# A change to a kernel

A Trainium2 kernel in Tile for eight cores. Each change is traced through the code before it is run; then its result is given, and at the end why.

## The inputs

From the reference program:

~~~python
D_MODEL = 1024
BATCH = 1
SEQ = 1024
DEPTH = 1
HEAD_DIM = 64
CONV_HEADS = 4
ATTN_HEADS = 8
SGU_HEADS = 4
CONV_W = CONV_HEADS * HEAD_DIM
ATTN_W = ATTN_HEADS * HEAD_DIM
SGU_W = SGU_HEADS * HEAD_DIM
D_MIX = CONV_W + ATTN_W + SGU_W
D_IN_PROJ = 3 * CONV_W + 3 * ATTN_W + 2 * SGU_W
CONV_WIDTH = 3
Q_BLOCK = 128
CHUNK = 128
D_FF = 4 * D_MODEL
PLE_DIM = 256
EPS = 1e-6
kernel_name = "hybrid_conv_stickbreak_sgu_block"
_drawn_inputs = setup_float32
def setup_float32(seed: int = 0) -> dict:
    key = jax.random.key(0)
    ks = jax.random.split(key, 17)
    def nrm(k, shape, scale):
        return jax.random.normal(k, shape, jnp.float32) * scale
    def gain(k, shape):
        return 1.0 + 0.05 * jax.random.normal(k, shape, jnp.float32)
    return {
        "x": nrm(ks[0], (BATCH, SEQ, D_MODEL), 1.0),
        "p": nrm(ks[1], (DEPTH, BATCH, SEQ, PLE_DIM), 1.0),
        "norm1_g": gain(ks[2], (DEPTH, D_MODEL)),
        "w_in": nrm(ks[3], (DEPTH, D_MODEL, D_IN_PROJ), D_MODEL ** -0.5),
        "conv_w": nrm(ks[4], (DEPTH, CONV_WIDTH, CONV_W), CONV_WIDTH ** -0.5),
        "q_norm_g": gain(ks[5], (DEPTH, HEAD_DIM)),
        "k_norm_g": gain(ks[6], (DEPTH, HEAD_DIM)),
        "sgu_norm_g": gain(ks[7], (DEPTH, SGU_W)),
        "sgu_w": nrm(ks[8], (DEPTH, SGU_HEADS, CHUNK, CHUNK), CHUNK ** -0.5),
        "sgu_b": gain(ks[9], (DEPTH, SGU_HEADS, CHUNK)),
        "w_out": nrm(ks[10], (DEPTH, D_MIX, D_MODEL), D_MIX ** -0.5),
        "norm2_g": gain(ks[11], (DEPTH, D_MODEL)),
        "w_ff1": nrm(ks[12], (DEPTH, D_MODEL, D_FF), D_MODEL ** -0.5),
        "w_ff2": nrm(ks[13], (DEPTH, D_FF, D_MODEL), D_FF ** -0.5),
        "norm3_g": gain(ks[14], (DEPTH, D_MODEL)),
        "w_ple_gate": nrm(ks[15], (DEPTH, D_MODEL, D_MODEL), D_MODEL ** -0.5),
        "w_ple_proj": nrm(ks[16], (DEPTH, PLE_DIM, D_MODEL), PLE_DIM ** -0.5),
    }
def setup_float32(seed=0):
    import zlib
    import numpy as np
    out = dict(_drawn_inputs(seed))
    spreads = {}
    factors = {'q_norm_g': 5.839, 'k_norm_g': 5.822, 'sgu_norm_g': 5.89, 'sgu_b': 4.35, 'norm3_g': 35.417}
    for name, (base, spread) in spreads.items():
        noise = np.random.default_rng([zlib.crc32(name.encode()), seed]).standard_normal(out[name].shape)
        drawn = base * np.exp(spread * noise) if base else spread * noise
        out[name] = __import__('jax').numpy.asarray(drawn.astype(out[name].dtype))
    for name, factor in factors.items():
        out[name] = (out[name] * factor).astype(out[name].dtype)
    return out
def setup_inputs():
    return {k: jnp.asarray(v).astype(jnp.bfloat16) for k, v in setup_float32(0).items()}
~~~

## The kernel

This version passes the check below.

~~~python
from concourse import mybir
import concourse.bass as bass
BF = mybir.dt.bfloat16
F32 = mybir.dt.float32
F16 = mybir.dt.float16
AF = mybir.ActivationFunctionType
OP = mybir.AluOpType
AX = mybir.AxisListType
ET = mybir.EngineType
ALL = ("core_a", "core_b", "hbm")
G8 = [list(range(8))]
EPS = 1e-6
MASKV = -16384.0
PAD = 16
CS = [32, 64, 32]
CO = [0, 32, 96]
def input_shard_spec():
    return {
        "p": (None, None, ALL, None),
        "w_ff1": (None, None, ALL),
        "w_ff2": (None, ALL, None),
    }
def kernel(tc, ins, outs):
    nc = tc.nc
    with tc.sbuf_pool(name="sb", bufs=1) as sb, tc.psum_pool(name="psp", bufs=3) as psp, \
            tc.sbuf_pool(name="wk", bufs=2) as wk, \
            tc.manual_schedule(engines={ET.PE, ET.Activation, ET.DVE, ET.Pool, ET.SP}):
        _body(tc, nc, ins, outs, sb, psp, wk)
def _body(tc, nc, ins, outs, sb, psp, wk):
    PE, ACT, DVE, POOL, SP = nc.tensor, nc.scalar, nc.vector, nc.gpsimd, nc.sync
    x = ins["x"][0]
    w_in = ins["w_in"][0]
    out = outs[0][0]
    def psA(dt=F32):
        return psp.tile([128, 512 if dt == F32 else 1024], dt, name="pA", tag="A", bufs=3)
    def psB(dt=F32):
        return psp.tile([128, 512 if dt == F32 else 1024], dt, name="pB", tag="B", bufs=3)
    def psC(dt=F32):
        return psp.tile([128, 512 if dt == F32 else 1024], dt, name="pC", tag="C", bufs=2)
    xT = sb.tile([128, 8, PAD + 1024], BF, name="xT", tag="XT")
    w_qkv = sb.tile([128, 8, 192], BF, name="w_qkv")
    ga = sb.tile([8, 128], BF, name="ga")
    gb = sb.tile([24, 128], BF, name="gb")
    qg = sb.tile([64, 1], BF, name="qg")
    kg = sb.tile([64, 1], BF, name="kg")
    warm = sb.tile([128, 512], BF, name="warm")
    DVE.memset(warm[:], 0.0)
    mhalf = sb.tile([128, 6], F32, name="mhalf")
    POOL.memset(mhalf[:], -0.5)
    ident = sb.tile([128, 128], BF, name="ident")
    POOL.memset(ident[:], 0.0)
    POOL.affine_select(out=ident[:], in_=ident[:], compare_op=OP.not_equal, fill=1.0, base=0, pattern=[[-1, 128]], channel_multiplier=1)
    for g in range(4):
        SP.dma_start_transpose(out=xT[:, :, PAD + g * 256:PAD + (g + 1) * 256], in_=x[g * 256:(g + 1) * 256, :])
    pid_a = ACT.partition_id()
    POOL.dma_start(out=ga[:], in_=ins["norm1_g"][0].rearrange("(k p) -> k p", p=128))
    for j, base in enumerate((768, 1280, 1792)):
        ACT.dma_start(
            out=w_qkv[:, :, j * 64:(j + 1) * 64],
            in_=w_in[:, bass.ds(pid_a * 64 + base, 64)].rearrange("(k p) c -> p k c", p=128),
        )
    POOL.dma_start(out=qg[:], in_=ins["q_norm_g"].rearrange("o d -> d o"), allow_slow_non_contiguous=True)
    POOL.dma_start(out=kg[:], in_=ins["k_norm_g"].rearrange("o d -> d o"), allow_slow_non_contiguous=True)
    dumm = sb.tile([128, 4], F32, name="dumm")
    ACT.activation(dumm[:, 0:1], mhalf[:, 0:1], AF.Softplus)
    wsgu = sb.tile([128, 8, 512], BF, name="wsgu", tag="SG")
    SP.dma_start(out=wsgu[:], in_=w_in[:, 2304:2816].rearrange("(k p) c -> p k c", p=128))
    ws = sb.tile([128, 4, 128], BF, name="ws")
    SP.dma_start(out=ws[:], in_=ins["sgu_w"][0].rearrange("g t s -> t g s"))
    wconv = sb.tile([128, 8, 768], BF, name="wconv", tag="CV")
    SP.dma_start(out=wconv[:], in_=w_in[:, 0:768].rearrange("(k p) c -> p k c", p=128))
    SP.dma_start(out=gb[0:8, :], in_=ins["norm2_g"][0].rearrange("(k p) -> k p", p=128))
    SP.dma_start(out=gb[8:16, :], in_=ins["norm3_g"][0].rearrange("(k p) -> k p", p=128))
    SP.dma_start(out=gb[16:18, :], in_=ins["sgu_norm_g"][0].rearrange("(k p) -> k p", p=128))
    SP.dma_start(out=gb[18:24, :], in_=ins["conv_w"][0].rearrange("j (c p) -> (j c) p", p=128))
    bb = sb.tile([128, 2, 128], BF, name="bb")
    for g in range(4):
        SP.dma_start(out=bb[(g % 2) * 64:(g % 2) * 64 + 64, g // 2, :], in_=ins["sgu_b"][0][g, :].partition_broadcast(64))
    w_out = sb.tile([128, 8, 1024], BF, name="w_out", tag="WO")
    SP.dma_start(out=w_out[:], in_=ins["w_out"][0].rearrange("(k p) c -> p k c", p=128))
    w1 = sb.tile([128, 8, 512], BF, name="w1")
    SP.dma_start(out=w1[:], in_=ins["w_ff1"][0].rearrange("(k p) c -> p k c", p=128))
    POOL.memset(xT[:, :, 0:PAD], 0.0)
    ident16 = sb.tile([128, 128], F16, name="ident16")
    POOL.tensor_copy(ident16[:], ident[:])
    usuf = sb.tile([128, 128], BF, name="usuf")
    maskneg = sb.tile([128, 128], BF, name="maskneg")
    ones = sb.tile([128, 128], BF, name="ones")
    ones32 = sb.tile([128, 128], F32, name="ones32")
    ident32 = sb.tile([128, 128], F32, name="ident32")
    POOL.memset(ones[:], 1.0)
    POOL.memset(usuf[:], 1.0)
    POOL.affine_select(out=usuf[:], in_=usuf[:], compare_op=OP.is_gt, fill=0.0, base=0, pattern=[[-1, 128]], channel_multiplier=1)
    POOL.memset(maskneg[:], MASKV)
    POOL.affine_select(out=maskneg[:], in_=maskneg[:], compare_op=OP.is_ge, fill=0.0, base=0, pattern=[[-1, 128]], channel_multiplier=1)
    POOL.memset(ones32[:], 1.0)
    POOL.tensor_copy(ident32[:], ident[:])
    rstd9 = sb.tile([128, 9], F32, name="rstd9")
    POOL.memset(rstd9[:, 0:1], 1.0)
    pid_v = DVE.partition_id()
    def WARM(n, alloc=psA):
        wp = alloc()
        for _ in range(n):
            PE.matmul(wp[:], warm[:, 0:128], warm[:], start=True, stop=True)
    WARM(15)
    g1f = sb.tile([128, 8], F32, name="g1f")
    gbf = sb.tile([128, 24], F32, name="gbf")
    g2f, g3f, sgf = gbf[:, 0:8], gbf[:, 8:16], gbf[:, 16:18]
    cwf = gbf[:, 18:24].rearrange("p (j c) -> p c j", c=2)
    qgf = sb.tile([64, 1], F32, name="qgf")
    kgf = sb.tile([64, 1], F32, name="kgf")
    t6 = sb.tile([128, 8, 3], F32, name="t6")
    r6 = sb.tile([128, 8, 3], F32, name="r6")
    c1k = sb.tile([128, 1], BF, name="c1k")
    DVE.memset(c1k[:], 1.0 / 1024)
    xsq = sb.tile([128, 4, 8, 256], BF, name="xsq", tag="X")
    vd = sb.tile([128, 8, 2, 64], BF, name="vd")
    qT = sb.tile([128, 1024], F16, name="qT")
    kT = sb.tile([128, 1024], F16, name="kT")
    DVE.memset(qT[64:128, :], 0.0)
    DVE.memset(kT[64:128, :], 0.0)
    def GA():
        t = psC(BF)
        PE.transpose(t[:, 0:8], ga[:], ident[0:8, 0:8])
        DVE.tensor_copy(g1f[:], t[:, 0:8])
        for k in range(8):
            if k % 3 == 2:
                ACT.activation(w_qkv[:, k], w_qkv[:, k], AF.Copy, scale=g1f[:, k:k + 1])
            else:
                DVE.tensor_scalar(w_qkv[:, k], w_qkv[:, k], g1f[:, k:k + 1], None, OP.mult)
    def SQv(g):
        sl = slice(PAD + g * 256, PAD + (g + 1) * 256)
        DVE.tensor_tensor(xsq[:, g, 0:5], xT[:, 0:5, sl], xT[:, 0:5, sl], OP.mult)
    def SQa(g):
        sl = slice(PAD + g * 256, PAD + (g + 1) * 256)
        ACT.activation(xsq[:, g, 5:8], xT[:, 5:8, sl], AF.Square)
    st = psC()
    def ST(g):
        for ii in range(2):
            for k in range(8):
                PE.matmul(st[:, 2 * g + ii:2 * g + ii + 1], xsq[:, g, k, ii * 128:(ii + 1) * 128], c1k[:], start=(k == 0), stop=(k == 7), skip_group_check=True)
    pairs = {}
    def Q(g, parts=(0, 1)):
        if 0 in parts:
            pairs[g] = psB()
        qv = pairs[g][:, 0:384].rearrange("p (i c) -> p i c", i=2)
        for ii in parts:
            i = 2 * g + ii
            for k in range(8):
                PE.matmul(qv[:, ii, :], xT[:, k, PAD + i * 128:PAD + (i + 1) * 128], w_qkv[:, k, :], start=(k == 0), stop=(k == 7))
    qns = {}
    sqs = {}
    def NaA(g):
        qv = pairs[g][:, 0:384].rearrange("p (i c) -> p i c", i=2)
        sqs[g] = wk.tile([128, 2, 128], F32, name="sq")
        ACT.activation(sqs[g][:], qv[:, :, 0:128], AF.Square)
    def NaB(g):
        i0, i1 = 2 * g, 2 * g + 2
        DVE.tensor_scalar(t6[:, i0:i1, 2], st[:, i0:i1], EPS, None, OP.add)
        qs = wk.tile([128, 2, 2], F32, name="qs")
        DVE.tensor_reduce(qs[:], sqs[g][:].rearrange("p i (a d) -> p i a d", a=2), AX.X, OP.add)
        eq = wk.tile([128, 2], F32, name="eq")
        DVE.tensor_scalar(eq[:], t6[:, i0:i1, 2], EPS, None, OP.mult)
        DVE.scalar_tensor_tensor(t6[:, i0:i1, 0:2], qs[:], 1.0 / 64, eq[:].unsqueeze(2).to_broadcast([128, 2, 2]), OP.mult, OP.add)
        POOL.tensor_tensor(r6[:, i0:i1], t6[:, i0:i1], mhalf[:].rearrange("p (a b) -> p a b", a=2), OP.pow)
    def Na(g):
        NaA(g)
        NaB(g)
    def Nb(g):
        qv = pairs[g][:, 0:384].rearrange("p (i c) -> p i c", i=2)
        i0, i1 = 2 * g, 2 * g + 2
        qn = wk.tile([128, 2, 128], F16, name="qn")
        DVE.tensor_tensor(qn[:].rearrange("p i (a d) -> p i a d", a=2), qv[:, :, 0:128].rearrange("p i (a d) -> p i a d", a=2),
                          r6[:, i0:i1, 0:2].unsqueeze(3).to_broadcast([128, 2, 2, 64]), OP.mult)
        qns[g] = qn
    def VD(g):
        qv = pairs[g][:, 0:384].rearrange("p (i c) -> p i c", i=2)
        if g > 0:
            DVE.tensor_tensor(vd[:, 2 * g:2 * g + 2], qv[:, :, 128:192].unsqueeze(2).to_broadcast([128, 2, 2, 64]),
                              r6[:, 2 * g:2 * g + 2, 2:3].unsqueeze(3).to_broadcast([128, 2, 2, 64]), OP.mult)
            return
        for ii in range(2):
            i = 2 * g + ii
            ACT.activation(vd[:, i], qv[:, ii, 128:192].unsqueeze(1).to_broadcast([128, 2, 64]), AF.Copy, scale=r6[:, i, 2:3])
    def TQ(g):
        tq = psC(F16)
        for ii in range(2):
            PE.transpose(tq[:, ii * 128:(ii + 1) * 128], qns[g][:, ii, :], ident16[:])
        sl = slice(g * 256, (g + 1) * 256)
        DVE.tensor_scalar(qT[0:64, sl], tq[0:64, 0:256], qgf[:], None, OP.mult)
        ACT.activation(kT[0:64, sl], tq[64:128, 0:256], AF.Copy, scale=kgf[:])
    spall = sb.tile([128, 4608], BF, name="spall", tag="SPL")
    lball = sb.tile([128, 4608], BF, name="lball", tag="LBL")
    order = []
    pos = 0
    for hf in range(2):
        for j in reversed(range(4 * (hf + 1))):
            t0 = max(128 * j, 512 * hf)
            n = 512 * (hf + 1) - t0
            order.append((hf, j, t0, n, pos))
            pos += n
    sums = {}
    zs = {}
    def Z(ix, alloc=None):
        hf, j, t0, n, ps0 = order[ix]
        diag = t0 == 128 * j
        z = (alloc or psA)()
        PE.matmul(z[:, 0:n], kT[:, j * 128:(j + 1) * 128], qT[:, t0:t0 + n], start=True, stop=not diag, skip_group_check=True)
        if diag:
            PE.matmul(z[:, 0:128], ident[:], maskneg[:], start=False, stop=True, skip_group_check=True)
        ACT.activation(spall[:, ps0:ps0 + n], z[:, 0:n], AF.Softplus)
        if alloc is None:
            ACT.activation(lball[:, ps0:ps0 + n], z[:, 0:n], AF.Softplus, scale=-1.0)
        else:
            ACT.activation(z[:, 0:n], z[:, 0:n], AF.Softplus, scale=-1.0)
            zs[ix] = z
    def SUMS(ix):
        hf, j, t0, n, ps0 = order[ix]
        if j == 0:
            return
        off = t0 - 512 * hf
        mine = spall[:, ps0:ps0 + n]
        top = 4 * (hf + 1) - 1
        if j == top:
            sums[ix + 1] = (mine, off)
            return
        pt, poff = sums[ix]
        S = sb.tile([128, n], BF, name=f"S{ix}")
        if poff > off:
            DVE.tensor_copy(S[:, 0:poff - off], mine[:, 0:poff - off])
        DVE.tensor_tensor(S[:, poff - off:n], mine[:, poff - off:n], pt, OP.add)
        sums[ix + 1] = (S[:], off)
    Ps = {}
    def P(ix, alloc=None):
        hf, j, t0, n, ps0 = order[ix]
        off = t0 - 512 * hf
        top = j == 4 * (hf + 1) - 1
        p = zs[ix] if alloc is None else alloc()
        PE.matmul(p[:, 0:n], usuf[:], spall[:, ps0:ps0 + n], start=alloc is not None, stop=False, skip_group_check=True)
        if alloc is not None:
            PE.matmul(p[:, 0:n], ident[:], lball[:, ps0:ps0 + n], start=False, stop=top, skip_group_check=True)
        if not top:
            pt, poff = sums[ix]
            PE.matmul(p[:, poff - off:n], ones[:], pt, start=False, stop=True, skip_group_check=True)
        Ps[ix] = p
    oT = sb.tile([128, 8, 128], BF, name="oT")
    os_ = {}
    ws_ = {}
    def E(ix):
        hf, j, t0, n, ps0 = order[ix]
        w = wk.tile([128, 512], BF, name="wt", bufs=5)
        ACT.activation(w[:, 0:n], Ps[ix][:, 0:n], AF.Exp, scale=-1.0)
        ws_[ix] = w
    def O(ix):
        hf, j, t0, n, ps0 = order[ix]
        off = t0 - 512 * hf
        if hf not in os_:
            os_[hf] = psC()
            first = True
        else:
            first = False
        PE.matmul(os_[hf][:, off:512], vd[:, j].rearrange("p a d -> p (a d)"), ws_[ix][:, 0:n], start=first, stop=j == 4 * (hf + 1) - 1, skip_group_check=True)
    def OC(hf, a, b):
        DVE.tensor_copy(oT[:, hf * 4 + a:hf * 4 + b, :], os_[hf][:, a * 128:b * 128].rearrange("p (r t) -> p r t", r=b - a))
    SQv(0)
    SQa(0)
    GA()
    SQv(1)
    SQa(1)
    ST(0)
    Q(0)
    Na(0)
    ST(1)
    Q(1)
    SQv(2)
    SQa(2)
    DVE.tensor_scalar(qgf[:], qg[:], 0.125, None, OP.mult)
    DVE.tensor_copy(kgf[:], kg[:])
    Na(1)
    ST(2)
    Q(2)
    Nb(0)
    SQa(3)
    SQv(3)
    VD(0)
    TQ(0)
    Nb(1)
    Q(3, (0,))
    NaA(2)
    TQ(1)
    NaB(2)
    Q(3, (1,))
    NaA(3)
    Z(0)
    ST(3)
    Z(1)
    NaB(3)
    Z(2)
    Nb(2)
    SUMS(0)
    Z(3)
    TQ(2)
    WARM(3, psC)
    Nb(3)
    VD(1)
    TQ(3)
    VD(2)
    VD(3)
    Z(4)
    DVE.tensor_copy(rstd9[:, 1:9], r6[:, :, 2])
    rs2 = sb.tile([128, 2], F32, name="rs2")
    DVE.tensor_copy(rs2[:], rstd9[:, bass.ds(pid_v, 2)])
    dg = sb.tile([128, 130], F32, name="dg")
    DVE.tensor_scalar(dg[:, 0:2], ident32[:, 126:128], rs2[:, 0:1], None, OP.mult)
    DVE.tensor_scalar(dg[:, 2:130], ident32[:], rs2[:, 1:2], None, OP.mult)
    xg = sb.tile([128, 8, 130], BF, name="xg")
    DVE.tensor_tensor(xg[:], xT[:, :, bass.ds(pid_v * 128 + (PAD - 2), 130)], g1f[:].unsqueeze(2).to_broadcast([128, 8, 130]), OP.mult)
    SUMS(1)
    SUMS(2)
    SUMS(4)
    Z(5)
    Z(6, psB)
    Z(7, psB)
    Z(8, psB)
    Rp = psC()
    PE.matmul(Rp[:, 0:130], ones32[:], dg[:], start=True, stop=True)
    R = sb.tile([128, 130], F32, name="R")
    DVE.tensor_copy(R[:], Rp[:, 0:130])
    Z(9, psA)
    Z(10, psA)
    Z(11, psA)
    pv = psC()
    for k in range(8):
        PE.matmul(pv[:, 0:256], xg[:, k, 2:130], wsgu[:, k, 256:512], start=(k == 0), stop=(k == 7))
    SUMS(5)
    cv = sb.tile([128, 256], F32, name="cv")
    DVE.tensor_scalar(cv[:], pv[:, 0:256], rs2[:, 1:2], None, OP.mult)
    P(6)
    SUMS(6)
    hn = sb.tile([128, 8, 130], BF, name="hn")
    DVE.tensor_tensor(hn[:], xg[:], R[:].unsqueeze(1).to_broadcast([128, 8, 130]), OP.mult)
    pu = psC()
    for c in range(2):
        for k in range(8):
            PE.matmul(pu[:, c * 128:(c + 1) * 128], wsgu[:, k, c * 128:(c + 1) * 128], xg[:, k, 2:130], start=(k == 0), stop=(k == 7))
    P(7)
    SUMS(7)
    cu = sb.tile([128, 256], F32, name="cu")
    DVE.tensor_tensor(cu[:].rearrange("p (c t) -> p c t", c=2), pu[:, 0:256].rearrange("p (c t) -> p c t", c=2), R[:, 2:130].unsqueeze(1).to_broadcast([128, 2, 128]), OP.mult)
    wsm = sb.tile([128, 4, 128], BF, name="wsm")
    POOL.affine_select(out=wsm[:], in_=ws[:], compare_op=OP.is_ge, fill=0.0, base=0, pattern=[[0, 4], [-1, 128]], channel_multiplier=1)
    tb = psC(BF)
    PE.transpose(tb[:, 0:24], gb[:], ident[0:24, 0:24])
    DVE.tensor_copy(gbf[:], tb[:, 0:24])
    yT = sb.tile([128, 8, 128], BF, name="yT")
    def conv_mm(c, alloc):
        pc = alloc()
        pcv = pc[:, 0:390].rearrange("p (a t) -> p a t", a=3)
        for a in range(3):
            for k in range(8):
                PE.matmul(pcv[:, a], wconv[:, k, a * 256 + c * 128:a * 256 + (c + 1) * 128], hn[:, k], start=(k == 0), stop=(k == 7))
        return pcv
    def conv_dve(c, pcv):
        ah = wk.tile([128, 130], F32, name="ah")
        DVE.tensor_copy(ah[:], pcv[:, 2])
        yield
        u = wk.tile([128, 130], F32, name="u")
        DVE.tensor_tensor(u[:], ah[:], pcv[:, 1], OP.mult)
        yield
        a1 = wk.tile([128, 128], F32, name="a1")
        DVE.tensor_scalar(a1[:], u[:, 0:128], cwf[:, c, 0:1], None, OP.mult)
        DVE.scalar_tensor_tensor(a1[:], u[:, 1:129], cwf[:, c, 1:2], a1[:], OP.mult, OP.add)
        DVE.scalar_tensor_tensor(a1[:], u[:, 2:130], cwf[:, c, 2:3], a1[:], OP.mult, OP.add)
        DVE.tensor_tensor(yT[:, c], a1[:], pcv[:, 0, 2:130], OP.mult)
        yield
    P(8)
    SUMS(8)
    P(9)
    pc0 = conv_mm(0, psC)
    SUMS(9)
    SUMS(10)
    P(10)
    P(11)
    for _ in conv_dve(0, pc0):
        pass
    for ix in (6, 7, 8, 9, 10, 11):
        E(ix)
        O(ix)
        P(11 - ix, psB if ix < 9 else psA)
    xTo = sb.tile([128, 8, 128], BF, name="xTo")
    DVE.tensor_copy(xTo[:], xT[:, :, bass.ds(pid_v * 128 + PAD, 128)])
    for ix in (5, 4, 3, 2, 1, 0):
        E(ix)
        O(ix)
        if ix == 4:
            OC(1, 0, 4)
        if ix == 1:
            OC(0, 0, 3)
    OC(0, 3, 4)
    ybr = sb.tile([128, 8, 128], BF, name="ybr")
    with tc.collective(replica_groups=G8, shared_outs=[ybr[:]], sems=1) as cc:
        inc = cc.remote_dma_broadcast_einops(ybr[:], oT[:], remote_sem=cc.sems[0], rearrange="R p S f -> S p R f")
        cc.wait_inc(cc.sems[0], inc, acquire=[ybr[:]])
    gv = sb.tile([128, 4, 64], F32, name="gv")
    ACT.activation(gv[:].rearrange("p g d -> p (g d)"), cv[:], AF.Gelu)
    gu = sb.tile([128, 2, 128], F32, name="gu")
    ACT.activation(gu[:].rearrange("p c t -> p (c t)"), cu[:], AF.Gelu)
    tw = psB(BF)
    for g in range(4):
        PE.transpose(tw[:, g * 128:(g + 1) * 128], wsm[:, g], ident[:])
    pc1 = conv_mm(1, psA)
    wsT = sb.tile([128, 4, 128], BF, name="wsT")
    DVE.tensor_copy(wsT[:], tw[:, 0:512].rearrange("p (g t) -> p g t", g=4))
    gsq = sb.tile([128, 4, 64], F32, name="gsq")
    gs = sb.tile([128, 4], F32, name="gs")
    DVE.tensor_tensor(gsq[:], gv[:], gv[:], OP.mult)
    DVE.tensor_reduce(gs[:], gsq[:], AX.X, OP.add)
    DVE.tensor_scalar(gs[:], gs[:], 1.0 / 64, EPS, OP.mult, OP.add)
    POOL.tensor_tensor(gs[:], gs[:], mhalf[:, 0:4], OP.pow)
    ACT.activation(dumm[:, 1:2], mhalf[:, 0:1], AF.Sigmoid)
    ph = [psB(), psB()]
    def wo(kk, a, b, first=False, last=False):
        for q in range(2):
            phv = ph[q][:].rearrange("p (m t) -> p m t", m=4)
            for m in range(4):
                PE.matmul(phv[:, m, a:b], w_out[:, kk, (q * 4 + m) * 128:(q * 4 + m + 1) * 128], yT[:, kk, a:b],
                          start=(first and m == 0), stop=last, skip_group_check=True)
    wo(0, 0, 128, first=True)
    WARM(2)
    cd = conv_dve(1, pc1)
    next(cd)
    next(cd)
    DVE.tensor_copy(yT[0:64, 2:6, :], ybr[0:64].rearrange("p (a b) t -> p a b t", b=2)[:, :, 0, :])
    DVE.tensor_copy(yT[64:128, 2:6, :], ybr[64:128].rearrange("p (a b) t -> p a b t", b=2)[:, :, 1, :])
    next(cd)
    vn = sb.tile([128, 4, 64], BF, name="vn")
    DVE.tensor_tensor(vn[:], gv[:], gs[:].unsqueeze(2).to_broadcast([128, 4, 64]), OP.mult)
    for k in range(8):
        ACT.activation(w1[:, k], w1[:, k], AF.Copy, scale=g2f[:, k:k + 1])
    for kk in range(2, 6):
        wo(kk, 0, 32)
    wo(1, 0, 128)
    sv = psA()
    for c in range(2):
        for b in range(2):
            PE.matmul(sv[b * 64:(b + 1) * 64, c * 128:(c + 1) * 128], vn[:, 2 * c + b, :], wsT[:, 2 * c + b, :], start=True, stop=True, skip_group_check=True)
    wo(2, 32, 128)
    wo(3, 32, 128)
    def SGT(a, b):
        for c in range(2):
            t1 = wk.tile([128, 128], F32, name="t1")
            DVE.scalar_tensor_tensor(t1[:, a:b], sv[:, c * 128 + a:c * 128 + b], sgf[:, c:c + 1], bb[:, c, a:b], OP.mult, OP.add)
            DVE.tensor_tensor(yT[:, 6 + c, a:b], t1[:, a:b], gu[:, c, a:b], OP.mult)
    SGT(0, 32)
    pT = sb.tile([128, 2, 128], BF, name="pT")
    hT = [sb.tile([128, 8, CS[c]], BF, name=f"hT{c}") for c in range(3)]
    hallb = sb.tile([128, 8192], BF, name="hallb", tag="HA")
    hall = [hallb[:, 64 * CO[c]:64 * (CO[c] + CS[c])].rearrange("p (r k f) -> p r k f", r=8, k=8) for c in range(3)]
    w2 = sb.tile([128, 4, 1024], BF, name="w2")
    wg = sb.tile([128, 8, 1024], BF, name="wg", tag="XT")
    with tc.collective(replica_groups=G8, shared_outs=[hallb[:]], sems=3) as cc:
        incs = []
        for c in range(3):
            a, b = CO[c], CO[c] + CS[c]
            if c == 1:
                SGT(32, 128)
                wo(4, 32, 128)
                wo(5, 32, 128)
            if c != 2:
                bb_ = b if c == 0 else 128
                for kk in (6, 7):
                    wo(kk, a, bb_, last=(kk == 7))
            for q in range(2):
                DVE.tensor_tensor(hT[c][:, q * 4:(q + 1) * 4, :], ph[q][:].rearrange("p (m t) -> p m t", m=4)[:, :, a:b], xTo[:, q * 4:(q + 1) * 4, a:b], OP.add)
            incs.append(cc.remote_dma_broadcast_einops(hall[c], hT[c][:], remote_sem=cc.sems[c], repeat="R p k f -> S p R k f"))
        for c in range(3):
            cc.wait_inc(cc.sems[c], incs[c], acquire=[hall[c]])
    fin = sb.tile([128, 4608], BF, name="fin", tag="SPL")
    hsq = fin[:, 0:1024]
    hsqv = [hsq[:, 8 * CO[c]:8 * (CO[c] + CS[c])].rearrange("p (k t) -> p k t", k=8) for c in range(3)]
    for c in range(3):
        DVE.tensor_tensor(hsqv[c], hT[c][:], hT[c][:], OP.mult)
    s2 = psC()
    for c in range(3):
        for k in range(8):
            PE.matmul(s2[:, CO[c]:CO[c] + CS[c]], ones[:], hsqv[c][:, k, :], start=(k == 0), stop=(k == 7), skip_group_check=True)
    R2 = sb.tile([128, 128], F32, name="R2")
    DVE.tensor_scalar(R2[:], s2[:, 0:128], 1.0 / 1024, EPS, OP.mult, OP.add)
    DVE.reciprocal(R2[:], R2[:])
    WARM(3)
    pleT = sb.tile([128, 8, 128], BF, name="pleT")
    def PLE():
        tpp = psA(BF)
        for k in range(2):
            PE.transpose(tpp[:, k * 128:(k + 1) * 128], p_own[:, k * 128:(k + 1) * 128], ident[:])
        DVE.tensor_copy(pT[:], tpp[:, 0:256].rearrange("p (k t) -> p k t", k=2))
        yield
        for h in range(2):
            pp = psA()
            for m in range(4):
                for k in range(2):
                    PE.matmul(pp[:, m * 128:(m + 1) * 128], w_ple[:, k, (h * 4 + m) * 128:(h * 4 + m + 1) * 128], pT[:, k], start=(k == 0), stop=(k == 1))
            ACT.copy(pleT[:, h * 4:(h + 1) * 4, :], pp[:].rearrange("p (m t) -> p m t", m=4))
            yield
    fTb = sb.tile([128, 4096], BF, name="fTb", tag="LBL")
    fT = [fTb[:, 32 * CO[c]:32 * (CO[c] + CS[c])].rearrange("p (m t) -> p m t", m=4) for c in range(3)]
    def F1(c):
        n = 8 * CS[c]
        for m in range(4):
            pf = psA()
            for k in range(8):
                PE.matmul(pf[:, 0:n], w1[:, k, m * 128:(m + 1) * 128], hall[c][:, :, k, :], start=(k == 0), stop=(k == 7))
            rl = wk.tile([128, 512], BF, name="rl")
            ACT.activation(rl[:, 0:n], pf[:, 0:n], AF.Relu)
            DVE.tensor_tensor(fT[c][:, m, :], rl[:, 0:n], rl[:, 0:n], OP.mult)
            yield
    PIECES = {0: [(0, 8)], 1: [(0, 8)], 2: [(0, 4), (4, 4)]}
    snd02 = sb.tile([128, 4096], BF, name="snd02", tag="CV")
    snd1 = sb.tile([128, 4096], BF, name="snd1", tag="SG")
    rcvb = sb.tile([128, 8192], BF, name="rcvb", tag="WO")
    rcv02, rcv1 = rcvb[:, 0:4096], rcvb[:, 4096:8192]
    def pieces(c, t02, t1):
        base = {0: t02[:, 0:2048], 1: t1[:, 0:4096], 2: t02[:, 2048:4096]}[c]
        o, r = 0, []
        for (_, nd) in PIECES[c]:
            w = 8 * nd * CS[c]
            r.append(base[:, o:o + w].rearrange("p (s k f) -> p s k f", s=8, k=nd))
            o += w
        return r
    snd = [pieces(c, snd02, snd1) for c in range(3)]
    rcv = [pieces(c, rcv02, rcv1) for c in range(3)]
    def F2(c):
        n = 8 * CS[c]
        with tc.collective(replica_groups=G8, shared_outs=[rcv[c][i] for i in range(len(PIECES[c]))], sems=len(PIECES[c])) as cc:
            for pi, (d0, nd) in enumerate(PIECES[c]):
                for dc in range(d0, d0 + nd):
                    p2 = psB()
                    for m in range(4):
                        PE.matmul(p2[:, 0:n], w2[:, m, dc * 128:(dc + 1) * 128], fT[c][:, m, :], start=(m == 0), stop=(m == 3))
                    dst = snd[c][pi][:, :, dc - d0, :]
                    src = p2[:, 0:n].rearrange("p (r t) -> p r t", r=8)
                    if dc % 2 == 1 or c == 2:
                        ACT.copy(dst, src)
                    else:
                        DVE.tensor_copy(dst, src)
                    if dc == d0 + nd - 1:
                        inc = cc.remote_dma_broadcast_einops(rcv[c][pi], snd[c][pi], remote_sem=cc.sems[pi], rearrange="R p S k f -> S p R k f")
                        cc.wait_inc(cc.sems[pi], inc, acquire=[rcv[c][pi]])
                    if dc < 7:
                        yield
        yield
    acc = [sb.tile([128, 8, CS[c]], BF, name=f"acc{c}") for c in range(3)]
    h2b = [fin[:, 1024 + 8 * CO[c]:1024 + 8 * (CO[c] + CS[c])].rearrange("p (k t) -> p k t", k=8) for c in range(3)]
    sq3 = [fin[:, 2048 + 8 * CO[c]:2048 + 8 * (CO[c] + CS[c])].rearrange("p (k t) -> p k t", k=8) for c in range(3)]
    st3 = sb.tile([128, 6], F32, name="st3")
    accf = sb.tile([128, 512], F32, name="accf")
    def S_dve(c, parts):
        w = 8 // parts
        a_ = accf[:, 0:8 * CS[c]].rearrange("p (k f) -> p k f", k=8)
        prs[c, 0] = a_
        for h in range(parts):
            DVE.tensor_reduce(a_[:, w * h:w * (h + 1), :], rcv[c][0][:, :, w * h:w * (h + 1), :].rearrange("p r k f -> p k f r"), AX.X, OP.add)
            yield
    prs = {}
    def S_pe(c, pi):
        d0, nd = PIECES[c][pi]
        w = nd * CS[c]
        pr = psB()
        for r in range(8):
            PE.matmul(pr[:, 0:w], ident[:], rcv[c][pi][:, r].rearrange("p k f -> p (k f)"), start=(r == 0), stop=(r == 7))
        prs[c, pi] = pr[:, 0:w].rearrange("p (k f) -> p k f", k=nd)
    def H2(c, pi):
        d0, nd = PIECES[c][pi]
        cs = CS[c]
        ds_ = slice(d0, d0 + nd)
        a_ = acc[c][:, ds_, :]
        DVE.tensor_tensor(a_, prs[c, pi], R2[:, CO[c]:CO[c] + cs].unsqueeze(1).to_broadcast([128, nd, cs]), OP.mult)
        yield
        DVE.tensor_tensor(h2b[c][:, ds_, :], a_, hT[c][:, ds_, :], OP.add)
        ACT.activation(sq3[c][:, ds_, :], h2b[c][:, ds_, :], AF.Square)
        yield
    pgs = {}
    sts = {}
    def ST3(c, pi):
        d0, nd = PIECES[c][pi]
        cs = CS[c]
        if d0 == 0:
            sts[c] = psC()
        st_ = sts[c]
        for k in range(d0, d0 + nd):
            PE.matmul(st_[0:cs, 0:1], sq3[c][:, k, :], c1k[:], start=(k == 0), stop=(k == 7), skip_group_check=True)
        if d0 + nd == 8:
            DVE.tensor_scalar(st3[0:cs, 2 * c:2 * c + 1], st_[0:cs, 0:1], EPS, None, OP.add)
            POOL.tensor_tensor(st3[0:cs, 2 * c + 1:2 * c + 2], st3[0:cs, 2 * c:2 * c + 1], mhalf[0:cs, 0:1], OP.pow)
            dg3 = wk.tile([64, 64], F32, name="dg3")
            DVE.tensor_scalar(dg3[0:cs, 0:cs], ident32[0:cs, 0:cs], st3[0:cs, 2 * c + 1:2 * c + 2], None, OP.mult)
            sts[c] = dg3
    def G(c, pi):
        d0, nd = PIECES[c][pi]
        cs = CS[c]
        if d0 == 0:
            pgs[c] = psA()
        pgv = pgs[c][:, 0:8 * cs].rearrange("p (m t) -> p m t", m=8)
        for k in range(d0, d0 + nd):
            for m in range(8):
                PE.matmul(pgv[:, m], wg[:, k, m * 128:(m + 1) * 128], h2b[c][:, k, :], start=(k == 0 and m == 0), stop=(k == 7), skip_group_check=True)
    obTs = {}
    def POST(c):
        cs = CS[c]
        pgv = pgs[c][:, 0:8 * cs].rearrange("p (m t) -> p m t", m=8)
        Rp3 = psC()
        PE.matmul(Rp3[:, 0:cs], ones32[0:cs, :], sts[c][0:cs, 0:cs], start=True, stop=True)
        R3 = wk.tile([128, 64], F32, name="R3")
        DVE.tensor_copy(R3[:, 0:cs], Rp3[:, 0:cs])
        gt = wk.tile([128, 8, 64], F32, name="gt")
        gtv = gt[:, :, 0:cs]
        sg = wk.tile([128, 8, 64], BF, name="sg")
        sgv = sg[:, :, 0:cs]
        DVE.tensor_tensor(gtv, pgv, R3[:, 0:cs].unsqueeze(1).to_broadcast([128, 8, cs]), OP.mult)
        yield
        ACT.activation(sgv, gtv, AF.Sigmoid)
        yield
        DVE.tensor_tensor(sgv, sgv, pleT[:, :, CO[c]:CO[c] + cs], OP.mult)
        yield
        obT = wk.tile([128, 8, 64], BF, name="obT")
        DVE.tensor_tensor(obT[:, :, 0:cs], sgv, h2b[c][:], OP.add)
        obTs[c] = obT
        yield
    outv = out.rearrange("(r p) c -> p r c", p=128)
    PB = [64, 0, 96]
    ob = sb.tile([128, 1024], BF, name="ob")
    og = sb.tile([128, 8, 1024], BF, name="og", tag="X")
    def OUTT(c):
        cs = CS[c]
        to = psC(BF)
        for m in range(8):
            PE.transpose(to[0:cs, m * 128:(m + 1) * 128], obTs[c][:, m, 0:cs], ident[:])
        w = 576
        DVE.tensor_copy(ob[PB[c]:PB[c] + cs, 0:w], to[0:cs, 0:w])
        ACT.copy(ob[PB[c]:PB[c] + cs, w:1024], to[0:cs, w:1024])
    def SEND(c, cc):
        cs = CS[c]
        o_ = og[PB[c]:PB[c] + cs]
        inc = cc.remote_dma_broadcast_einops(o_, ob[PB[c]:PB[c] + cs], remote_sem=cc.sems[c], repeat="R p f -> S p R f")
        cc.wait_inc(cc.sems[c], inc, acquire=[o_])
        SP.dma_start(out=outv[CO[c]:CO[c] + cs, :, :], in_=o_)
    def WG(i, pool=False):
        k, h = i // 2, (i % 2) * 512
        if pool:
            POOL.tensor_scalar(wg[:, k, h:h + 512], wg[:, k, h:h + 512], g3f[:, k:k + 1], None, OP.mult)
            return
        ACT.activation(wg[:, k, h:h + 512], wg[:, k, h:h + 512], AF.Copy, scale=g3f[:, k:k + 1])
    def run(gen, k=1000):
        for _ in range(k):
            if next(gen, "end") == "end":
                break
    run(F1(0))
    DVE.tensor_copy(w2[0:1, 0, 0:1], hall[2][0:1, 0, 0, 0:1])
    SP.dma_start(out=w2[:], in_=ins["w_ff2"][0].rearrange("(k p) c -> p k c", p=128))
    p_own = sb.tile([128, 256], BF, name="p_own")
    w_ple = sb.tile([128, 2, 1024], BF, name="w_ple")
    DVE.tensor_copy(p_own[0:1, 0:1], hall[2][0:1, 0, 0, 0:1])
    SP.dma_start(out=p_own[:], in_=ins["p"][0, 0])
    SP.dma_start(out=w_ple[:], in_=ins["w_ple_proj"][0].rearrange("(k p) c -> p k c", p=128))
    DVE.tensor_copy(wg[0:1, 0, 0:1], hall[2][0:1, 0, 0, 0:1])
    SP.dma_start(out=wg[:], in_=ins["w_ple_gate"][0].rearrange("(k p) c -> p k c", p=128))
    run(F1(1))
    f = F2(1)
    run(f, 7)
    WG(0)
    run(f)
    WG(1)
    for i in range(13, 16):
        WG(i, True)
    f = F2(0)
    pl = PLE()
    sd1 = S_dve(1, 8)
    for i in range(8):
        run(f, 1)
        if i < 7:
            WG(2 + i)
        if i in (1, 4, 5):
            run(pl, 1)
        if i > 3:
            run(sd1, 1)
    run(f)
    run(pl)
    f = F1(2)
    for i in range(4):
        run(f, 1)
        if i < 3:
            run(sd1, 1)
        WG(9 + i)
    run(f)
    f = F2(2)
    run(sd1)
    for i in range(8):
        run(f, 1)
        if i == 3:
            run(H2(1, 0))
        if i == 6:
            ST3(1, 0)
    run(f)
    G(1, 0)
    p1, p0 = POST(1), POST(0)
    run(p1, 2)
    S_pe(0, 0)
    run(H2(0, 0))
    S_pe(2, 0)
    run(p1)
    S_pe(2, 1)
    with tc.collective(replica_groups=G8, shared_outs=[og[:]], sems=3) as cc:
        OUTT(1)
        run(H2(2, 0))
        run(H2(2, 1))
        SEND(1, cc)
        ST3(0, 0)
        G(0, 0)
        ST3(2, 0)
        ST3(2, 1)
        run(p0, 2)
        G(2, 0)
        G(2, 1)
        run(p0)
        p2 = POST(2)
        run(p2, 2)
        OUTT(0)
        SEND(0, cc)
        run(p2)
        OUTT(2)
        SEND(2, cc)
~~~

## The check

Each version is built for the chip and then run in the instruction-level simulator with its race detector on. The run must end, and the outputs must be finite and agree with the reference within bounds. A version can fail by a data race, a semaphore race, a deadlock, NaN or inf, wrong values, a read of memory that it has not written, or a refusal by the build. The simulator fills memory that was never written with NaN and refuses most reads of bytes that still belong to an earlier tile. Tile gives a tile its slot at its first write; tiles of one tag take their slots in the order in which the code first writes them, while other ready work may be reordered; a deadlock over slots is found when the kernel is built.

## Change 1, to the kernel above

~~~diff
--- before.py
+++ after.py
@@ -1,5 +1,6 @@
 from concourse import mybir
 import concourse.bass as bass
+from concourse.replica_groups import get_cc_xor_peer_info
 BF = mybir.dt.bfloat16
 F32 = mybir.dt.float32
 F16 = mybir.dt.float16
@@ -630,6 +631,8 @@
     PB = [64, 0, 96]
     ob = sb.tile([128, 1024], BF, name="ob")
     og = sb.tile([128, 8, 1024], BF, name="og", tag="X")
+    for r in range(8):
+        POOL.memset(og[:, r], 0.0)
     def OUTT(c):
         cs = CS[c]
         to = psC(BF)
@@ -641,8 +644,14 @@
     def SEND(c, cc):
         cs = CS[c]
         o_ = og[PB[c]:PB[c] + cs]
-        inc = cc.remote_dma_broadcast_einops(o_, ob[PB[c]:PB[c] + cs], remote_sem=cc.sems[c], repeat="R p f -> S p R f")
-        cc.wait_inc(cc.sems[c], inc, acquire=[o_])
+        for arm in tc.SwitchCoreId([ET.Pool], n=128):
+            r = arm.logical % 8
+            base = arm.logical - r
+            peers = [get_cc_xor_peer_info(base + i, i) for i in range(8)]
+            cc.remote_dma(o_[:, r, :], ob[PB[c]:PB[c] + cs], remote_sem=cc.sems[c], pid=peers[r].peer_pid,
+                          routing_id=peers[r].peer_routing_id, dma_engine_mask=peers[r].peer_dma_mask)
+            if r == 0:
+                cc.wait_inc(cc.sems[c], sum(bin(p.peer_dma_mask).count("1") for p in peers), acquire=[o_])
         SP.dma_start(out=outv[CO[c]:CO[c] + cs, :, :], in_=o_)
     def WG(i, pool=False):
         k, h = i // 2, (i % 2) * 512
~~~

### Trace

1. Hunks in order.
   - Import hunk: brings in `get_cc_xor_peer_info`. No memory is touched.
   - `og` hunk: eight `POOL.memset(og[:, r], 0.0)`, r = 0..7, each [128, 1024] BF16, on `og` (tag "X", bufs=1, shared with `xsq`).
   - `SEND` hunk: drops `remote_dma_broadcast_einops` and its unconditional `wait_inc`. It adds a Pool `SwitchCoreId` with 128 arms. Each arm issues one `cc.remote_dma` into `o_[:, r, :]` with `cc.sems[c]`; a `wait_inc` follows only for `r == 0`. The `SP.dma_start` from `o_` to `out` stays, outside the switch.

2. Slot of the moved first write. `xsq` is 4·8·256·2 = 16384 bytes per partition, and `og` is 8·1024·2 = 16384. Does the memset take bytes still being read? The last readers of `xsq` are the `ST(3)` matmuls, and they come long before the memsets in code order. Tile adds the release wait, and nothing before `ST(3)` depends on the memsets. Tag order stays `xsq` then `og`, so no slot cycle forms.

3. Operands of the memsets. They write BF16 in SBUF from Pool, with no PSUM operand. The nearest Pool compute instructions are the earlier `gs` pow and the later `WG(i, True)` on `wg`, which touch other tiles. The later `st3` pow waits behind them on the queue, which costs time only. Closed.

4. Does each memset cover what `SEND` reads? r = 0 covers `og[:, 0]` and r = 7 covers `og[:, 7]`, so all 128 partitions and all 8 rows are written. The slices `PB[c]:PB[c]+CS[c]` are 64:96 for c=0, 0:64 for c=1 and 96:128 for c=2. Together they are 128 partitions. No byte read by SP is unwritten on any core, whether or not a remote write arrives, so NaN from unwritten memory is excluded here.

5. Which core receives? `peers = [get_cc_xor_peer_info(base + i, i) for i in range(8)]`. By the helper's name and arguments, peer i of core base+i is (base+i) xor i, and base is a multiple of 8.
   - Arm 0: r=0, base=0, `peers[0]` is 0 xor 0 = 0, itself.
   - Arm 3: r=3, `peers[3]` is 3 xor 3 = 0.
   - Arm 7: r=7, `peers[7]` is 7 xor 7 = 0.
   Every core therefore sends its `ob` slice to the group's core 0, into row r. Row 0 comes from core 0 by a self-send, row 3 from core 3 and row 7 from core 7. The destination `o_[:, r, :]` is [cs, 1024] and the source `ob[PB[c]:PB[c]+cs]` is [cs, 1024], so shapes agree.

6. Semaphore on core 0. The awaited value is the sum of the set bits of eight masks, one per incoming transfer including the self-send. Is an increment of one per engine in the mask right? The Trainium skill on DMA engines says that participating engines each post a +1 after their data, and that only the full count shows that everything landed. The sum is consistent with that. How `remote_dma` counts is not printed; no mismatch can be shown from these lines. Each c has its own `cc.sems[c]`, so transfer c=1 cannot satisfy the wait of c=0 or c=2. No race of increments is visible.

7. Can a peer's write land on core 0 before its memset? The collective lists `shared_outs=[og[:]]`, and the memsets precede that `with` in program order. Tile orders the collective's claim on `og` after its earlier writes. The signal to the peers belongs to the collective and is not printed. No unordered pair follows from the lines shown.

8. The read on core 0. `wait_inc(..., acquire=[o_])` lies in the r=0 arm on Pool, and the SP DMA reads `o_` afterwards. Tile tracks the acquire of `o_` and the later read, so SP follows the Pool block. On core 0, row r holds core r's slice, and `outv[CO[c]:..., :, :]` takes p from the partition and r from the row. This matches the old layout, so core 0's `out` is right.

9. The other cores. On core 3 the arm sends to core 0 and has no `wait_inc`. Which writes reach core 3's `og`? Step 5 shows that no arm names any destination but base, so the only writer of core 3's `og` is the memset. Core 3's own row 3 is not filled locally either, since its transfer goes to core 0. `SP.dma_start(out=outv[...], in_=o_)` stands outside the `if r == 0` and runs on every core. Core 3 stores zeros for c=1, then c=0, then c=2, which covers all 1024 rows of its `out`. Core 7 does the same.

10. Can another line give cores 1 to 7 the result? `out` is written only in `SEND`, and `og` only by the memset and the remote transfers. The previous `repeat="R p f -> S p R f"` delivered all pieces to every core, and its removal takes that with it. `input_shard_spec` covers inputs only; no line gives `out` an owner core. Thus seven of eight copies of `out` are finite zeros. Whether the comparison reads all copies or only core 0's is left out of the printed lines.

11. Hang check. Cores 1 to 7 never wait on `cc.sems[c]` and receive no increment there. Core 0 waits for eight transfers, and each of cores 0 to 7 issues one per c in the order 1, 0, 2. No send is behind a `wait_inc` on its own `cc.sems[c]`. No cycle is visible.

12. Weighing. Slots, coverage, shapes and core 0's count show no failure in the printed code. The finding with certain effect on any schedule is step 9: zeros in the output of seven cores. If every core's `out` is compared, the values are wrong; if only core 0's is compared, the version passes, with the riskiest access, SP's read of `o_`, closed by the `wait_inc` with `acquire=[o_]`. The forecast is finite wrong values, with real doubt over which copies are read.

Verdict before the run: it gives wrong values (chance of passing: 36 in 100).

### Result

The version passed the check.

## Why change 1 passed

A near version read memory that it had not written, or went out of bounds:

~~~text
concourse.bass_interp.WorkerFailure: Worker process crashed during simulation: 2 (exit code 1), 3 (exit code 1), 4 (exit code 1), 5 (exit code 1), 6 (exit code 1), 7 (exit code 1), 8 (exit code 1)
Worker 2 raised RuntimeError: Attempt to read data for sbuf tensor og_942 (id: 126) accessed memory that's potentially conflicting with
- xsq_196 (line 117, id: 36)
(The other workers' errors are in this exception's `raised`, and on stderr.)
~~~

From that version to this one:

~~~diff
--- before.py
+++ after.py
@@ -632,4 +632,6 @@
     ob = sb.tile([128, 1024], BF, name="ob")
     og = sb.tile([128, 8, 1024], BF, name="og", tag="X")
+    for r in range(8):
+        POOL.memset(og[:, r], 0.0)
     def OUTT(c):
         cs = CS[c]
~~~

The easiest break is the final `SP.dma_start(out=outv[CO[c]:CO[c] + cs, :, :], in_=o_)`, which every core runs, although each arm now pushes one slice, by its `pid=`, into row `r` of one destination core. On a core that gets no push, the only possible writer of `og` is `POOL.memset(og[:, r], 0.0)`. Eight memsets of [128, 1024] fill all 128 partitions and rows 0 to 7, and the three slices (0:64, 64:96, 96:128) lie inside them.

The near version lacks only those two lines. There `og` shares tag "X" with `xsq`, 16384 bytes per partition each, so the read met bytes still belonging to `xsq_196`; workers 2 to 8 crashed and worker 1 is not listed. Seven crashes of eight fit one receiving core, likely the first; the printed message gives worker 2's text only.

On the receiving core, `wait_inc` executes nothing itself: it declares the count, and the later SP read of `o_`, in `acquire=[o_]`, waits for it. After the join that wait uses the largest total over the arms. The other cores send zeros to their `out`. The pass shows that the check accepts this, likely because it compares one core's copy. The deciding rule, that a tile's bytes must be its own before a read, comes from the message.

On a chip. No chip run of this version is shown, and a pass in the simulator leaves that open.

The trace in hindsight. Step 9 traced the data correctly: only core 0 of the group receives, and the others store zeros. Step 12 then turned "if every core's `out` is compared" into the forecast, with no printed line saying that all eight copies are compared. The code pointed the other way: `if r == 0` puts the count on one core, every push is aimed at that core, and the memsets serve only to make the other cores' reads legal. That is a consistent gather to one core.

Step 11 also misread the wait: `wait_inc` holds no engine, so "Core 0 waits" is true only of the later read of `o_` and of the kernel's end. Step 8 rightly names the acquire, but its "SP follows the Pool block" is loose: SP's read waits for the declared count, and `wait_inc` does not hold Pool. Step 11's "Cores 1 to 7 never wait on `cc.sems[c]` and receive no increment there" is false: the SP read stands after the join, so it waits for the largest total on those cores too, and the join pads their count up to it. Steps 2 and 4 closed the slot and coverage risks properly.

To carry over. When a broadcast becomes a gather to one core but every core still reads the buffer, check that a local write covers all the bytes read on the cores that receive nothing, and do not assume that their outputs are compared.
